# A change to a kernel

A Trainium2 kernel in raw Bass. Each change is traced through the code before it is run; then its result is given, and at the end why.

## The inputs

From the reference program:

~~~python
D_MODEL = 2048
BATCH = 1
SEQ = 512
DEPTH = 1
D_MIX = D_MODEL
WIDTH_A = D_MIX // 2
WIDTH_B = D_MIX - WIDTH_A
CHUNK = 128
HEADS_A = 8
DH_A = WIDTH_A // HEADS_A
HEADS_B = 16
DH_B = WIDTH_B // HEADS_B
Q_BLOCK = 128
EPS = 1e-6
SPLIT_SIZES = (WIDTH_A, WIDTH_A, WIDTH_A, WIDTH_B, WIDTH_B, WIDTH_B, WIDTH_B, HEADS_B)
D_IN = sum(SPLIT_SIZES)
DEPTH_2 = 2
GRID_W = 64
CTX_LEN = 256
GLA_HEADS = 4
GLA_DK = 256
GLA_DV = 256
GLA_KEY_W = GLA_HEADS * GLA_DK
GLA_VAL_W = GLA_HEADS * GLA_DV
GLA_GATE_RANK = 16
GLA_TAU = 16.0
GLA_CHUNK = 64
CONV_W = D_MODEL // 2
CONV_K = 3
POOL_W = D_MODEL
POOL_WINDOWS = (2, 4, 8, 16)
POOL_GROUP = POOL_W // len(POOL_WINDOWS)
E_SIZES = (GLA_KEY_W, GLA_VAL_W, GLA_GATE_RANK, GLA_GATE_RANK, GLA_KEY_W, GLA_VAL_W,
           CONV_W, CONV_W, CONV_W, CONV_W)
E_IN = sum(E_SIZES)
E_STATE_COLS = GLA_KEY_W + GLA_VAL_W + 2 * GLA_GATE_RANK
E_MIX = GLA_VAL_W + CONV_W
O_IN = 2 * POOL_W
LN_EPS = 1e-5
_drawn_inputs = setup_inputs
def setup_inputs(seed=0):
    out = dict(first_inputs(seed))
    for name, value in second_inputs(seed + 1).items():
        if name != "x":
            out[name + "_2"] = value
    return out
def setup_inputs(seed=0):
    import zlib
    import numpy as np
    out = dict(_drawn_inputs(seed))
    spreads = {}
    factors = {'b_ada': 4.917,
     'ln_v_b': 8.0,
     'ctx_2': 8.0,
     'c_ctx_2': 8.0,
     'b_ada_2': 6.424,
     'w_gate_f_2': 8.0,
     'b_gate_f_2': 8.0,
     'w_gate_b_2': 8.0,
     'b_gate_b_2': 8.0,
     'gla_norm_w_2': 47.913,
     'pool_scale_2': 46.305}
    for name, (base, spread) in spreads.items():
        noise = np.random.default_rng([zlib.crc32(name.encode()), seed]).standard_normal(out[name].shape)
        drawn = base * np.exp(spread * noise) if base else spread * noise
        out[name] = jnp.asarray(drawn.astype(out[name].dtype))
    for name, factor in factors.items():
        out[name] = (out[name] * factor).astype(out[name].dtype)
    return out
~~~

## The kernel

This version passes the check below. Parts that the changes do not touch are left out, as marked.

~~~python
import numpy as np
import concourse.bass as bass
from concourse import mybir
P = 128
D = 2048
S = 512
SC = 256
KT = D // P
GC = 512
NT = S // P
NTC = SC // P
EPS, LN_EPS = 1e-6, 1e-5
ALPHA = float(np.float32(4.0 ** 0.25))
TAU = 16.0
HEADS_A, HEADS_B, DH_B = 8, 16, 64
# ... lines 16 to 53 left out
        g.append(dict(name="pool", i=i, n=4, w=f"w_pool_2.{i}", col=0, width=GC, mode="T", operand=6,
                      kt=4, tile0=4 * i, tok=S, part=None))
    add("wo3", "w_out_o_2", 0, 4, "T", 7)
    first = {}
    kc = 0
# ... lines 59 to 71 left out
GROUPS, FIRST, CHUNKS = plan()
DVE_EVAC = ("wo1", "wo2", "wo3", "xp", "pool")
N_START = 8
VEC = {}
# ... lines 76 to 78 left out
    VEC[_n] = _at
# ... lines 80 to 86 left out
assert KT in [T_HEAD + sum(T_LEVEL[:n + 1]) for n in range(len(LEVELS))]
# ... lines 88 to 125 left out
TMP = 0
AT_X_TOK, AT_START, AT_WS_RAW = 0, 8192, 16384
AT_RSTD_X, AT_PARK = 6144, 6656
START_RING, SLABS, SLAB = 6, 4, 4
AT_VA, AT_K, AT_V, AT_WST, AT_BS, AT_F, AT_FQ = 2048, 6144, 10240, 14336, 15360, 16384, 16896
AT_NEGF, AT_LOGIT, AT_PT, AT_OTOK, AT_QST, AT_KST = 2048, 3072, 4096, 5120, 14336, 15360
AT_XRES, AT_SQ, AT_RSTD, AT_SUM, AT_QSUM = 2048, 4096, 8192, 12544, 13568
AT_MR, AT_SHIFT, AT_MEAN, AT_MSQ = 6144, 6656, 7168, 7680
# ... lines 134 to 141 left out
AT_OUT = 8704
ARENA = 17408
class Build:
    def __init__(self, nc, A, out):
        self.nc, self.A, self.out = nc, A, out
# ... lines 147 to 149 left out
        self.op_hi = sb("op_hi", [P, KT, S], f32r)
        self.op_lo = sb("op_lo", [P, KT, S], f32r)
        self.Y = sb("Y", [P, KT, S])
        self.w_raw = sb("w_raw", [P, RAW, 2, GC])
        self.w_hi = sb("w_hi", [P, RING, GC], f32r)
        self.w_lo = sb("w_lo", [P, RING, GC], f32r)
        self.a_raw = sb("a_raw", [P, 2, 2, GC])
# ... lines 157 to 159 left out
        self.vec = sb("vec", [P, NVEC])
        self.mod = sb("mod", [P, 144 + 32])
        self.bf = sb("bf", [P, 1])
        self.small = sb("small", [P, 96])
        self.eps = sb("eps", [P, 1])
        self.arena = sb("arena", [P, ARENA])
        self.ps = nc.alloc_psum_tensor("ps", [P, 8, GC], f32)
        c = self.const
        self.ident, self.ones = c[:, 0:P], c[:, P:2 * P]
# ... lines 169 to 175 left out
        self.c_sp = nc.dram_tensor("conv_spill", (P, 2 * GLA_HEADS, 4 * S), f32, kind="Internal").ap()
# ... lines 177 to 182 left out
    def at(self, word, *shape):
        n = 1
        for k in shape:
            n *= k
        assert word + n <= ARENA, (word, shape)
        v = self.arena[:, word:word + n]
        if len(shape) == 2:
            v = v.rearrange("p (a b) -> p a b", a=shape[0])
        if len(shape) == 3:
            v = v.rearrange("p (a b c) -> p a b c", a=shape[0], b=shape[1])
        return v
    def sem(self, name):
        if name not in self.sems:
            self.sems[name] = self.nc.alloc_semaphore(name)
        return self.sems[name]
# ... lines 198 to 209 left out
def ordinal(n):
    return sum(x["part"] is not None for x in GROUPS[:n])
# ... lines 212 to 216 left out
def sync_program(B, sp):
    A, sem, at = B.A, B.sem, B.at
# ... lines 219 to 239 left out
            sp.wait_ge(sem("part_tile"), 2 * (m - START_RING) + 2)
# ... lines 241 to 245 left out
    def weights(n, m, r=0):
# ... lines 247 to 252 left out
        if by_blocks(g):
            block, half = divmod(m, 2)
# ... lines 255 to 262 left out
    def modulation(n, m):
# ... lines 264 to 266 left out
        src = A["w_ada"][0] if part < 12 else A["w_ada_2"][(part - 12) // 12]
        src = src.rearrange("(k p) n -> p k n", p=P)
# ... lines 269 to 272 left out
            sp.wait_ge(sem("part_tile"), KT * o + 2 * m - 2)
# ... lines 274 to 276 left out
        before = n and GROUPS[n - 1]["part"] is not None
# ... lines 278 to 286 left out
                sp.wait_ge(sem("scaled"), 4 * (n != FIRST["ek"]) + m + 1)
# ... lines 288 to 337 left out
    def beside_store(k, i):
        sp.wait_ge(sem("beside_left"), i * 8 + (4 * k + 8))
        rows = B.c_sp[:, 2 * i + k, :] if isinstance(i, int) else \
            B.c_sp[:, bass.ds(i * 2 + k, 1), :].rearrange("p o w -> p (o w)")
        sp.dma_start(rows, B.a_raw[:, :, :, :].rearrange("p a b c -> p (a b c)")).then_inc(sem("beside_stored"), 16)
    def head_turn(i):
        g = GROUPS[FIRST["beside"]]
        for m in range(KT):
# ... lines 346 to 348 left out
            cols = slice(col, col + GC) if isinstance(i, int) else bass.ds(i * 2 * GC + col, GC)
# ... lines 350 to 362 left out
    def state_in():
        sp.wait_ge(sem("states_spilled"), 16)
        sp.wait_ge(sem("gates_cleared"), 2)
        head_loads(0)
    def conv_loads(i, m):
# ... lines 368 to 372 left out
        if 0 <= j < 8:
            if j >= CONV_SLOTS:
                sp.wait_ge(sem("conv_done"), j - CONV_SLOTS + 1)
            src = B.c_sp.rearrange("p (v h) (t s) -> p v (h t) s", v=4, t=4)
# ... lines 377 to 380 left out
    sp.dma_start(at(AT_BS, 1, HEADS_A * P)[:, 0, :],
                 A["b_s"].rearrange("o h t -> o (h t)").to_broadcast([P, HEADS_A * P])).then_inc(sem("bs_in"), 16)
    names = [x["name"] for x in GROUPS]
    for n, name in enumerate(names):
# ... lines 385 to 399 left out
        if name == "f":
            sp.wait_ge(sem("op_tile"), KT)
            sp.wait_ge(sem("va_used"), 4 * SLABS)
            for r, v in enumerate(("ln_v_g", "ln_v_b")):
                sp.dma_start(at(TMP, 2, 1024)[:, r, :], A[v].to_broadcast([P, 1024])).then_inc(sem("ln_rows_in"), 16)
        if name == "q" and g["i"] == 0:
            sp.wait_ge(sem("f_summed"), 1)
            sp.dma_start(B.f_sp, B.arena[96:112, AT_F:AT_F + S]).then_inc(sem("f_spilled"), 16)
            sp.wait_ge(sem("f_spilled"), 16)
# ... lines 409 to 414 stand in the diff
            sp.dma_start(at(AT_CTOK, NTC, D), A["ctx_2"][0].rearrange("(n p) d -> p n d", p=P)).then_inc(sem("ctx_in"), 16)
# ... lines 416 to 427 stand in the diff
        sp.dma_start(dst[32:33, d, :], B.A[b][0:1, cols]).then_inc(signal, 16)
N_ROW_LOADS = 12
LAG = 3
def pool_program(B, pool):
    nc, sem, at = B.nc, B.sem, B.at
    pool.wait_ge(sem("acc_step"), 6)
    for b in range(4 * SLABS):
# ... lines 435 to 437 left out
        pool.dma_start(B.w_raw[:, b % RAW, :, :],
                       B.weight(GROUPS[g])[:, kt:kt + 2, GROUPS[g]["col"]:GROUPS[g]["col"] + GC])\
# ... lines 440 to 442 left out
    for h in range(HEADS_B):
        rows, others = (slice(DH_B * (x % 2), DH_B * (x % 2 + 1)) for x in (h, h + 1))
# ... lines 445 to 448 left out
        nc.gpsimd.tensor_copy(queries[rows, h % 2, :], B.Y[rows, 8 + h // 2, :])
# ... lines 450 to 456 left out
    nc.gpsimd.memset(B.small[0:1, 95:96], 0.0).then_inc(sem("gates_cleared"), 1)
    pool.wait_ge(sem("states_out"), 1)
    nc.gpsimd.memset(at(AT_WG, 1, 512)[0:33, 0, :], 0.0)
    nc.gpsimd.drain()
# ... lines 461 to 466 stand in the diff
    loads = 0
    def vector(name, src):
        nonlocal loads
        k, n = VEC[name], src.shape[0]
        while n:
            r, q = divmod(k, P)
            m = min(n, P - q)
            act.dma_start(rows[q:q + m, r, :], src[0:m, :]).then_inc(sem("rows_in"), 16)
            loads += 1
            k, n = k + m, n - m
            src = src[m:, :] if n else src
    cut = lambda a: a.rearrange("(k p) -> k p", p=P)
    vector("c", cut(A["c"][0]))
    vector("c2", cut(A["c_2"][0]))
    vector("cc", cut(A["c_ctx_2"]))
    vector("norm_g", cut(A["norm_g"][0]))
# ... lines 483 to 492 left out
def scalar_program(B, act):
    nc, sem, at, ps, Y = B.nc, B.sem, B.at, B.ps, B.Y
    ACT = mybir.ActivationFunctionType
    f32 = mybir.dt.float32
    Act = nc.scalar.activation
    def high_tile(c, width):
# ... lines 499 to 501 left out
        if c >= RING:
            act.wait_ge(sem("w_used"), c - RING + 1)
        Act(B.w_hi[:, c % RING, 0:width], B.w_raw[:, raw, c % 2, 0:width], ACT.Copy).then_inc(sem("hi_done"), 1)
    def step(n, t):
        c, k, width = GROUPS[n]["kc"], GROUPS[n]["kt"], GROUPS[n]["width"]
        after = GROUPS[n + 1]["width"] if n + 1 < len(GROUPS) else 0
# ... lines 508 to 511 left out
    def ahead(n):
        c, k, width = GROUPS[n]["kc"], GROUPS[n]["kt"], GROUPS[n]["width"]
        after = GROUPS[n + 1]["width"] if n + 1 < len(GROUPS) else 0
        if k == KT and after == width and not early(n) and not split_behind(n, 0) \
                and GROUPS[n]["name"] not in ("wo1", "ck", "cv", "wo2", "wo3"):
            with act.Fori(0, 2) as r:
                for t in range(c + 4, c + 12):
# ... lines 519 to 521 left out
                    act.wait_ge(sem("w_used"), r * 8 + (t - RING + 1))
                    Act(B.w_hi[:, t % RING, 0:width], B.w_raw[:, raw, t % 2, 0:width],
                        ACT.Copy).then_inc(sem("hi_done"), 1)
        else:
            for t in range(early(n), k):
# ... lines 527 to 532 stand in the diff
                context_beside(n, t)
    def split_beside(n, t):
        g = GROUPS[n]
# ... lines 536 to 547 left out
    def high_operand(k):
        Act(B.op_hi[:, k, :], Y[:, k, :], ACT.Copy).then_inc(sem("op_high"), 1)
# ... lines 550 to 557 left out
            high_tile(GROUPS[n]["kc"] + 4 + t, GC)
# ... lines 559 to 564 left out
    def split_hi(operand, src, tok=S, tiles=KT, ready=None):
        if operand:
            last = max(x["kc"] + x["kt"] for x in GROUPS if x["operand"] == operand - 1)
            act.wait_ge(sem("w_used"), last)
        for t in range(tiles):
            Act(B.op_hi[:, t, 0:tok], src(t), ACT.Copy).then_inc(sem("op_high"), 1)
            if 4 <= t < 4 + early(first_use(operand)):
                step(first_use(operand), t - 4)
    def context_operand(k):
        last_host = FIRST["wo1"] + (2 if k < 12 else 3)
        act.wait_ge(sem("part_taken"), ordinal(last_host))
# ... lines 576 to 578 left out
        act.wait_ge(sem("w_used"), GROUPS[FIRST["wo1"] + 3]["kc"] + k + 1)
        x = at(TMP, 4, S)[:, k % 4, 0:SC]
        Act(x, context_slot(ps, k), ACT.Identity, scale=B.mod[:, 160 + k:161 + k], bias=B.mod[:, 144 + k:145 + k])\
# ... lines 582 to 584 left out
    def from_mod(operand, tok=S, m=None):
        def src(t):
# ... lines 587 to 597 left out
        act.wait_ge(sem("variance"), 1)
# ... lines 599 to 601 left out
        Act(r, r, ACT.Exp, scale=-0.5).then_inc(sem("deviation"), 1)
# ... lines 603 to 612 left out
    def context_beside(n, t):
# ... lines 614 to 620 left out
            act.wait_ge(sem("variance"), 2)
# ... lines 622 to 624 left out
            Act(at(AT_RSTD, S), at(AT_RSTD, S), ACT.Exp, scale=-0.5).then_inc(sem("deviation"), 1)
        for d, at_tile in enumerate((6, 14)):
# ... lines 627 to 633 left out
            if place == (("ck", 0, 8), ("ck", 1, 0))[d]:
                nc.scalar.drain()
                Act(tc[:, d, :], tc[:, d, :], ACT.Ln, bias=1.0).then_inc(sem("ctx_log"), 1)
        for d, at_tile in enumerate((7, 11)):
            if place == ("ck", 1, at_tile):
# ... lines 639 to 641 left out
                Act(pair(d, 1), context_banks(ps, 1), ACT.Exp, scale=1.0 / TAU).then_inc(sem("ctx_decays"), 1)
        if g["name"] == "cv" and not g["i"] and t in (1, 4, 7, 10):
            j = t // 3
            act.wait_ge(sem("normed"), j + 1)
            for k in range(4 * j, 4 * j + 4):
                scale = B.vec[:, VEC["final_g"] + k:VEC["final_g"] + k + 1]
                last = Act(Y[:, k, :], Y[:, k, :], ACT.Copy, scale=scale)
            last.then_inc(sem("scaled"), 1)
        states = at(AT_STO, 8, GC)
        if place == ("cv", 1, 9):
            act.wait_ge(sem("ctx_states"), 1)
            Act(states[:, 0:2, :], ps[:, 0:2, :], ACT.Copy)
            Act(states[:, 2:4, :], ps[:, 6:8, :], ACT.Copy).then_inc(sem("states_out"), 1)
        if place == ("ek", 0, 12):
            act.wait_ge(sem("ctx_states"), 2)
            Act(states[:, 4:8, :], ps[:, 4:8, :], ACT.Copy).then_inc(sem("states_out"), 1)
    def group_squares(n, t):
        g = GROUPS[n]
        if g["name"] not in ("wo2", "wo3") or t != (SHIFTED_AT + 2 if g["i"] == 1 else SHIFTED_AT) or not g["i"]:
            return
        k, j = ("wo2", "wo3").index(g["name"]), g["i"] - 1
# ... lines 663 to 665 left out
        Act(at(AT_SQ, 2048), Y[:, 4 * j:4 * j + 4, :].rearrange("p a b -> p (a b)"),
            ACT.Square).then_inc(sem("tile_squared"), 1)
    def last_square(k, b):
# ... lines 669 to 674 stand in the diff
        Act(r, r, ACT.Ln, bias=B.eps[:, 0:1])
        nc.scalar.drain()
        Act(r, r, ACT.Exp, scale=-0.5).then_inc(sem("deviation"), 1)
    def stream_gain(k, t):
        g, b = (VEC[v] + 16 * k + t for v in ("ln_g", "ln_b"))
        return Act(Y[:, t, :], Y[:, t, :], ACT.Identity, scale=B.vec[:, g:g + 1], bias=B.vec[:, b:b + 1])
    def normed_operand():
        n = first_use(5)
        act.wait_ge(sem("w_used"), GROUPS[n]["kc"])
        for t in range(KT):
            act.wait_ge(sem("tile_normed"), t + 1)
# ... lines 686 to 688 left out
            Act(x, Y[:, t, :], ACT.Identity, scale=B.mod[:, 112 + t:113 + t], bias=B.mod[:, 96 + t:97 + t])
            nc.scalar.drain()
            Act(B.op_hi[:, t, :], x, ACT.Copy).then_inc(sem("op_high"), 1)
            if t >= 4:
# ... lines 693 to 695 left out
                if t % 4 == 3:
                    last.then_inc(sem("scaled"), 1)
        for t in range(12, KT):
            last = stream_gain(0, t)
        last.then_inc(sem("scaled"), 1)
# ... lines 701 to 704 left out
    Act(B.vec[:, 0:48], B.vec[:, 0:48], ACT.Silu).then_inc(sem("vec_ready"), 1)
    for t in range(KT):
        act.wait_ge(sem("turned"), t + 1)
        Act(Y[:, t, :], ps[:, 1 + t % 4, :], ACT.Copy).then_inc(sem("x_turned"), 1)
    norm()
    for slab in range(SLABS):
        for t in range(SLAB):
            k = SLAB * slab + t
            act.wait_ge(sem("modulated"), k + 1)
            Act(B.op_hi[:, k, :], slab_input(B, slab)[:, t, :], ACT.Copy).then_inc(sem("op_high"), 1)
    for c in range(4):
        high_tile(c, GROUPS[FIRST["f"]]["width"])
    for n, g in enumerate(GROUPS):
# ... lines 718 to 745 left out
            act.wait_ge(sem("w_used"), g["kc"] + g["kt"])
# ... lines 747 to 760 left out
        if name == "q":
            if i == 0:
                act.wait_ge(sem("spilled"), 16)
            Act(Y[:, 8 + 4 * i:12 + 4 * i, :], banks, ACT.Copy, scale=DH_B ** -0.5).then_inc(free, 1)
        if name == "k":
            Act(at(AT_K, 8, S)[:, 4 * i:4 * i + 4, :], banks, ACT.Copy).then_inc(free, 1)
        if name == "v":
            Act(at(AT_V, NT, 1024)[:, :, i * GC:(i + 1) * GC], banks, ACT.Copy).then_inc(free, 1)
# ... lines 769 to 781 left out
        if name == "cr":
            Act(B.arena[0:32, AT_RC:AT_RC + SC], ps[0:32, bank, 0:SC], ACT.Copy).then_inc(free, 1)
        if name == "ck":
            Act(at(AT_KC, NTC, 1024)[:, :, i * GC:(i + 1) * GC], ps[:, bank:bank + 2, :], ACT.Copy).then_inc(free, 1)
        if name == "cv":
            Act(at(AT_VC, NTC, 1024)[:, :, i * GC:(i + 1) * GC], ps[:, bank:bank + 2, :], ACT.Copy).then_inc(free, 1)
            if i == 1:
                from_mod(3)
        if name == "r":
            act.wait_ge(sem("gates_cleared"), 2)
            Act(B.arena[0:32, AT_RT:AT_RT + S], ps[0:32, bank, :], ACT.Copy).then_inc(free, 1)
        if name == "ek":
            act.wait_ge(sem("spilled"), 80)
            Act(Y[:, 4 * i:4 * i + 4, :], banks, ACT.Copy).then_inc(free, 1)
        if name == "eq":
            Act(Y[:, 8 + 4 * i:12 + 4 * i, :], banks, ACT.Copy, scale=DK ** -0.5).then_inc(free, 1)
        if name == "ev":
            Act(at(AT_VE, NT, 1024)[:, :, i * GC:(i + 1) * GC], banks, ACT.Copy).then_inc(free, 1)
        if name == "gt":
            Act(at(AT_GATE, KT, S)[:, 4 * i:4 * i + 4, :], banks, ACT.Silu).then_inc(free, 1)
        if name == "egb" and i == 1:
            act.wait_ge(sem("mixer_out"), 2)
# ... lines 804 to 831 stand in the diff
    return MOD_OPERANDS[operand]
UNITS = NT * HEADS_B
def attention_scalar(B, act):
    nc, sem, at, ps, Y = B.nc, B.sem, B.at, B.ps, B.Y
    ACT = mybir.ActivationFunctionType
    Act = nc.scalar.activation
    logit, p_t = at(AT_LOGIT, 2, S), at(AT_PT, 2, S)
    kc = GROUPS[FIRST["ua"]]["kc"]
# ... lines 840 to 842 left out
    def high_to(tiles):
        nonlocal made
        while made < tiles:
# ... lines 846 to 848 left out
            act.wait_ge(sem("w_used"), c - RING + 1)
            Act(B.w_hi[:, c % RING, :], B.w_raw[:, c // 2 % RAW, c % 2, :], ACT.Copy).then_inc(sem("hi_done"), 1)
            made += 1
    def pair_out(q):
        act.wait_ge(sem("o_turned"), q + 3)
        Act(Y[:, 8 + q, :], ps[:, 6, :], ACT.Copy).then_inc(sem("o_taken"), 1)
    for u in range(UNITS + 1):
        if u < UNITS:
            w = P * (u % 4 + 1)
            act.wait_ge(sem("logits"), u + 9)
            Act(logit[:, u % 2, 0:w], logit[:, u % 2, 0:w], ACT.Exp, bias=B.small[:, 8 + u % 2:9 + u % 2],
                accum_out=B.small[:, 16 + u % 16:17 + u % 16]).then_inc(sem("probs"), 1)
        if u >= 11 and u % 8 == 3:
            pair_out((u - 11) // 8)
        if u >= 1:
# ... lines 864 to 866 left out
            Act(p_t[:, (u - 1) % 2, 0:w], ps[:, 6, 0:w], ACT.Copy).then_inc(sem("p_taken"), 1)
        high_to(min(u + 3, UNITS + 4))
        if u % 16 == 15:
            turn = u // 16
            act.wait_ge(sem("w_used"), kc + KT * (turn + 1))
            act.wait_ge(sem("tmp_free"), turn + 1)
# ... lines 873 to 883 left out
    nc, sem, at, ps, Y = B.nc, B.sem, B.at, B.ps, B.Y
    ACT = mybir.ActivationFunctionType
    Act = nc.scalar.activation
# ... lines 887 to 890 left out
    kc = GROUPS[first]["kc"]
# ... lines 892 to 894 left out
    act.wait_ge(sem("part_tile"), KT * ordinal(first))
# ... lines 896 to 903 left out
                act.wait_ge(sem("w_used"), i * 32 + (c - RING + 1))
# ... lines 905 to 907 left out
            act.wait_ge(sem("w_used"), i * 32 + (kc + KT * (k + 1)))
# ... lines 909 to 921 left out
        Act(tmp, tmp, ACT.Exp, scale=-1.0)
# ... lines 923 to 959 left out
        Act(at(AT_R, 1, S), at(AT_R, 1, S), ACT.Exp, scale=-0.5).then_inc(sem("o_deviation"), 1)
# ... lines 961 to 963 left out
def tensor_program(B, pe):
    nc, sem, at, ps, Y = B.nc, B.sem, B.at, B.ps, B.Y
    f32 = mybir.dt.float32
    mm = nc.tensor.matmul
    def turn(out, src, rows=P):
        return nc.tensor.transpose(out, src, B.ident[0:rows, 0:rows])
# ... lines 970 to 975 left out
    def block_products(g, n, slot, t, low, taken=None):
        block, quarter = divmod(t, 4)
        if taken is not None:
            pe.wait_ge(sem("part_taken"), taken)
        dst = ps[:, 4 * (n % 2) + block, :]
        pieces = [(4 * quarter + k, slice(k * P, (k + 1) * P)) for k in range(4)]
        for k, cols in pieces:
            mm(dst, B.w_hi[:, slot, cols], B.op_hi[:, k, :], start=k == 0, stop=False)
        for k, cols in pieces:
            mm(dst, B.w_hi[:, slot, cols], B.op_lo[:, k, :], start=False, stop=False)
        pe.wait_ge(sem("lo_done"), low)
        for k, cols in pieces:
            last = mm(dst, B.w_lo[:, slot, cols], B.op_hi[:, k, :], start=False, stop=k == KT - 1)
        return last
    def tile_products(g, n, slot, t, low, taken=None, left=None):
# ... lines 991 to 994 left out
        hi, lo = B.w_hi[:, slot, :], B.w_lo[:, slot, :]
        if g["mode"] == "T":
            w, tok = g["width"], g["tok"]
            blocks = [(j, min(P, w - j * P)) for j in range((w + P - 1) // P)]
            for j, m in blocks:
# ... lines 1000 to 1005 left out
                cols = slice(j * P, j * P + m)
# ... lines 1007 to 1014 left out
        else:
            for j in range(g["tok"] // P):
                if j == 3 and taken is not None:
                    pe.wait_ge(sem("part_taken"), taken)
                rows = slice(j * P, j * P + P)
# ... lines 1020 to 1023 left out
            pe.wait_ge(sem("lo_done"), low)
# ... lines 1025 to 1027 left out
    def group(n, r=None):
# ... lines 1029 to 1041 left out
        for t in range(g["kt"]):
            pe.wait_ge(sem("hi_done"), c(g["kc"] + t + 1, 32))
            if by_blocks(g):
                pe.wait_ge(sem("op_tile"), KT * (g["operand"] + 1))
                block_products(g, n, (g["kc"] + t) % RING, t, g["kc"] + t + 1, taken if t == 12 else None)\
                    .then_inc(sem("w_used"), 1)
                last_sums(g["name"] == "wo3", t)
            else:
                pe.wait_ge(sem("op_high"), KT * g["operand"] + g["tile0"] + t + 1)
                tile_products(g, n, (g["kc"] + t) % RING, t, c(g["kc"] + t + 1, 32), taken if t == 0 else None)\
                    .then_inc(sem("w_used"), 1)
            if g["name"] in ("wo2", "wo3") and g["i"] == 1 and t == SHIFT_AT:
                pe.wait_ge(sem("shift_added"), ("wo2", "wo3").index(g["name"]) + 1)
                mm(ps[:, 4 * ((n + 1) % 2) + 2, :], B.ones, at(AT_SUM, S), start=True, stop=True)\
                    .then_inc(sem("shift_summed"), 1)
            context_beside(n, t)
            if hook and t == (11 if g["name"] == "cr" else 5):
                o = ordinal(n)
                pe.wait_ge(sem("part_tile"), c(KT * o, 2 * KT))
# ... lines 1061 to 1066 stand in the diff
        if t == 11:
            pe.wait_ge(B.bank_free[(n - 1) % 2], (n - 1) // 2 + 1)
# ... lines 1069 to 1074 stand in the diff
            if b == 3:
                last.then_inc(sem("summed"), 1)
            pe.wait_ge(sem("tile_squared"), 7 * k + 4 + b)
            last = mm(ps[:, bank + 1, :], B.ones, at(AT_SQ, 4, S)[:, b, :], start=False, stop=b == 3)
            if b == 3:
                last.then_inc(sem("squares_summed"), 1)
    def norm_squares():
        sqr = at(AT_SQ, 2, 4, S)
        for j in range(4):
            pe.wait_ge(sem("squared"), j + 1)
            for t in range(4):
                last = mm(ps[:, 7, :], B.ones, sqr[:, j % 2, t, :], start=j + t == 0, stop=j + t == 6)
            last.then_inc(sem("squares_summed"), 1)
    def context_logits(d):
        if d == 0:
            pe.wait_ge(B.bank_free[FIRST["cr"] % 2], FIRST["cr"] // 2 + 1)
            pe.wait_ge(sem("part_taken"), ordinal(FIRST["cr"]))
            pe.wait_ge(sem("variance"), 2)
# ... lines 1093 to 1168 left out
    rows = Y[:, 15, :].rearrange("p (r c) -> p r c", c=P)
    pe.wait_ge(sem("rows_in"), 16 * N_ROW_LOADS)
# ... lines 1171 to 1173 left out
        last = turn(ps[:, 0, r * P:r * P + k], rows[0:k, r, :], k)
# ... lines 1175 to 1182 left out
        last.then_inc(sem("turned"), 1)
    pe.wait_ge(sem("ws_in"), 16)
    for h in range(HEADS_A):
        last = turn(ps[:, 5 + h // 4, h % 4 * P:(h % 4 + 1) * P], at(AT_WS_RAW, HEADS_A, P)[:, h, :])
# ... lines 1187 to 1193 left out
            pe.wait_ge(sem("variance"), 1)
# ... lines 1195 to 1242 left out
    o = ordinal(F["beside"])
    pe.wait_ge(sem("part_taken"), o - 1)
    pe.wait_ge(sem("part_tile"), KT * o)
# ... lines 1246 to 1251 left out
    run(F["xp"] + 2, 1)
    run(F["gt"], 1)
    run(F["gt"] + 2, 1)
# ... lines 1255 to 1269 stand in the diff
    for n in (FIRST["v"], FIRST["v"] + 1):
        pe.wait_ge(B.bank_free[n % 2], n // 2 + 1)
    o = ordinal(FIRST["v"] + 2)
    pe.wait_ge(sem("part_taken"), o - 1)
    pe.wait_ge(sem("part_tile"), KT * o)
    reduce_parts((o - 1) % 2, ps[:, 7, :]).then_inc(sem("part_summed"), 1)
    pe.wait_ge(sem("value_normed"), 2)
    for h in range(HEADS_A):
        if h == HEADS_A - 1:
            pe.wait_ge(sem("part_taken"), o)
        for b in range(NT):
            last = mm(ps[:, h, b * P:(b + 1) * P], at(AT_VA, NT, 1024)[:, b, h * P:(h + 1) * P],
# ... lines 1282 to 1288 left out
def attention_tensor(B, pe, tile_products):
    nc, sem, at, ps, Y = B.nc, B.sem, B.at, B.ps, B.Y
    mm = nc.tensor.matmul
    keys, v = at(AT_K, 8, S), at(AT_V, NT, 1024)
    logit, p_t, o_tok = at(AT_LOGIT, 2, S), at(AT_PT, 2, S), at(AT_OTOK, 2, NT, P)
    kc = GROUPS[FIRST["ua"]]["kc"]
    def tile(s):
        turn, t = divmod(s, KT)
        pe.wait_ge(sem("hi_done"), kc + s + 1)
        def left(bank):
            pe.wait_ge(sem("gate_left"), 4 * turn + bank + 1)
        tile_products(GROUPS[FIRST["ua"] + turn], 0, (kc + s) % RING, t, kc + s + 1, left=left if t == 0 else None)\
            .then_inc(sem("w_used"), 1)
# ... lines 1302 to 1340 left out
def gla_tensor(B, pe, tile_products):
    nc, sem, at, ps = B.nc, B.sem, B.at, B.ps
    mm = nc.tensor.matmul
# ... lines 1344 to 1349 left out
    kc = GROUPS[FIRST["beside"]]["kc"]
    with pe.Fori(0, GLA_HEADS) as i:
        used = 0
# ... lines 1353 to 1361 left out
                    .then_inc(sem("w_used"), 1)
# ... lines 1363 to 1380 left out
        for n in range(len(LEVELS)):
# ... lines 1382 to 1385 left out
            for b in range(NT):
                block = slice(b * P, (b + 1) * P)
# ... lines 1388 to 1414 left out
        for a in range(2):
            cols = slice(a * P, (a + 1) * P)
# ... lines 1417 to 1428 left out
def vector_program(B, dve):
    nc, sem, at, ps, Y = B.nc, B.sem, B.at, B.ps, B.Y
    ALU, AX = mybir.AluOpType, mybir.AxisListType
    f32 = mybir.dt.float32
    V = nc.vector
# ... lines 1434 to 1436 left out
            dve.wait_ge(sem("w_used"), c - RING + 1)
        V.tensor_tensor(B.w_lo[:, c % RING, 0:width], B.w_raw[:, c // 2 % RAW, c % 2, 0:width],
                        B.w_hi[:, c % RING, 0:width].bitcast(f32), ALU.subtract).then_inc(sem("lo_done"), 1)
    def part_tile(n, t):
# ... lines 1441 to 1450 left out
            dve.wait_ge(sem("part_tile"), KT * o + t)
# ... lines 1452 to 1458 left out
        last.then_inc(sem("part_tile"), 1)
    def step(n, t):
        g = GROUPS[n]
        after = GROUPS[n + 1]["width"] if n + 1 < len(GROUPS) else 0
# ... lines 1463 to 1466 left out
            low_tile(g["kc"] + 4 + t, g["width"])
        elif after:
            low_tile(g["kc"] + 4 + t, after)
# ... lines 1470 to 1480 left out
        after = GROUPS[n + 1]["width"] if n + 1 < len(GROUPS) else 0
        before = GROUPS[n - 1]["part"] if n else None
# ... lines 1483 to 1488 left out
                    dve.wait_ge(sem("w_used"), r * 8 + (x - RING + 1))
# ... lines 1490 to 1511 left out
        V.scalar_tensor_tensor(out=v[:, :, 1:], in0=u[:, :, :-1], scalar=tap[0], in1=v[:, :, 1:],
                               op0=ALU.mult, op1=ALU.add)
        V.drain()
        V.scalar_tensor_tensor(out=v[:, :, :-1], in0=u[:, :, 1:], scalar=tap[2], in1=v[:, :, :-1],
                               op0=ALU.mult, op1=ALU.add)
# ... lines 1517 to 1524 left out
    def put_part(part, sums, col):
        bias = B.vec[:, VEC["b_ada"] + 4 * part:VEC["b_ada"] + 4 * part + 4]
# ... lines 1527 to 1530 left out
    def split_lo(t, src, tok=S, signal=True):
# ... lines 1532 to 1535 left out
    def modulate(operand, shift, scale, src, tok=S, ready=None):
        if operand:
            dve.wait_ge(sem("w_used"), last_use(operand - 1))
# ... lines 1539 to 1584 left out
            V.drain()
            V.tensor_tensor(s, s, x[:, 2:4, :], ALU.add)
        V.drain()
# ... lines 1588 to 1593 stand in the diff
            return
        k, i = ("wo2", "wo3").index(g["name"]), g["i"]
        if i == 1 and t == SHIFTED_AT:
            shift, y = at(AT_SHIFT, 1, S), Y[:, 0:4, :]
            dve.wait_ge(sem("shift_summed"), k + 1)
            V.tensor_scalar(shift[:, 0, :], ps[:, 4 * ((n + 1) % 2) + 2, :], -1.0 / GC, None, ALU.mult)
# ... lines 1600 to 1603 left out
        if i and t == SQUARED_AT:
# ... lines 1605 to 1610 left out
            if i == 3 and not k:
                b, gain = (B.vec[:, VEC[v]:VEC[v] + 16] for v in ("ln_b", "ln_g"))
                shift, scale = B.mod[:, 96:112], B.mod[:, 112:128]
                V.tensor_tensor(B.small[:, 72:88], b, scale, ALU.mult)
                V.drain()
                V.tensor_tensor(shift, shift, B.small[:, 72:88], ALU.add)
                V.tensor_tensor(scale, scale, gain, ALU.mult)
                V.drain()
        if t == (5 if by_blocks(g) else SCALED_AT):
            residual_scaled(k + 1, i)
        if by_blocks(g) and t in (6, 8, 12):
            block = (6, 8, 12).index(t)
# ... lines 1623 to 1640 stand in the diff
    def norm_tiles(first, count):
        y = Y[:, first:first + count, :]
        V.tensor_tensor(y, y, at(AT_RSTD, 1, S).to_broadcast([P, count, S]), ALU.mult)
        V.drain()
        V.tensor_tensor(y, y, at(AT_MR, 1, S).to_broadcast([P, count, S]), ALU.subtract)
        V.drain().then_inc(sem("tile_normed"), count)
    def normed_operand():
        n = first_use(5)
        norm_tiles(0, 1)
        norm_tiles(1, 1)
# ... lines 1651 to 1669 left out
    def stream_added(n, only=None):
# ... lines 1671 to 1693 left out
            dve.wait_ge(sem("w_used"), GROUPS[m]["kc"] + KT)
# ... lines 1695 to 1699 left out
            V.tensor_scalar(at(AT_RSTD, S), ps[:, 7, :], 1.0 / D, EPS, ALU.mult, ALU.add).then_inc(sem("variance"), 1)
        for j, chunk_at in enumerate(((0, 7), (0, 11), (1, 6), (1, 12))):
            if place == ("ck",) + chunk_at:
                dve.wait_ge(sem("deviation"), 2)
# ... lines 1704 to 1736 left out
    def slab_columns(slab):
        dve.wait_ge(sem("start_summed"), slab + 1)
        k = SLAB * slab
        bias = B.vec[:, VEC["b_ada"]:VEC["b_ada"] + 32].rearrange("p (v c) -> p v c", v=2)[:, :, k:k + SLAB]
# ... lines 1741 to 1743 left out
        V.scalar_tensor_tensor(out=B.mod[:, 16 + k:16 + k + SLAB], in0=B.mod[:, 16 + k:16 + k + SLAB], scalar=1.0,
                               in1=B.vec[:, VEC["norm_g"] + k:VEC["norm_g"] + k + SLAB], op0=ALU.add, op1=ALU.mult)
# ... lines 1746 to 1789 left out
                    .then_inc(sem("variance"), 1)
            if kt == 14:
                dve.wait_ge(sem("deviation"), 1)
# ... lines 1793 to 1809 left out
    def scaled(m):
# ... lines 1811 to 1814 left out
                dve.wait_ge(sem("scaled"), 4 * (m - 1) + t // 4 + 1)
# ... lines 1816 to 1819 left out
    for n, g in enumerate(GROUPS):
# ... lines 1821 to 1838 left out
            dve.wait_ge(sem("w_used"), g["kc"] + g["kt"])
# ... lines 1840 to 1862 left out
        if name in ("q", "k") and (name, i) != ("q", 0):
            dve.wait_ge(sem("ln_rows_in"), 32)
            row = at(TMP, 2, 1024)[:, (name == "k"):(name == "k") + 1, :]
# ... lines 1866 to 1902 left out
        if name in ("wo1", "wo2", "wo3"):
            k = ("wo1", "wo2", "wo3").index(name)
            if name == "wo1" and i == 3:
                context_low(KT - 2)
                context_low(KT - 1)
                continue
# ... lines 1909 to 1914 stand in the diff
                V.drain()
                s = at(AT_SUM, 2, S)
                V.tensor_tensor(s, Y[:, 0:2, :], Y[:, 2:4, :], ALU.add)
# ... lines 1918 to 1922 left out
                add_tiles(AT_SUM, Y[:, 4 * i:4 * i + 4, :])
            if k and i == 3:
                statistics(k - 1)
# ... lines 1926 to 1935 stand in the diff
            dve.wait_ge(sem("spilled"), 80 + 16 * (i + 1))
            V.drain()
            pool_vector(B, dve, i, banks, free, lambda t: step(n + 1, t))
        if name == "pool":
# ... lines 1940 to 1943 left out
            for t in range(4):
                f = 4 * i + t
                last = V.scalar_tensor_tensor(out=Y[:, f, :], in0=ps[:, bank + t, :],
                                              scalar=B.vec[:, VEC["pool_s"] + f:VEC["pool_s"] + f + 1],
# ... lines 1948 to 1951 left out
def attention_vector(B, dve):
    nc, sem, at, ps, Y = B.nc, B.sem, B.at, B.ps, B.Y
    ALU, AX = mybir.AluOpType, mybir.AxisListType
    V = nc.vector
    logit, neg_f, f_col, o_tok = at(AT_LOGIT, 2, S), at(AT_NEGF, 2, S), at(AT_FQ, NT, HEADS_B), at(AT_OTOK, 2, NT, P)
    kc = GROUPS[FIRST["ua"]]["kc"]
# ... lines 1958 to 1961 left out
    def low_to(tiles):
        nonlocal made
        while made < tiles:
            c = kc + made
            dve.wait_ge(sem("hi_done"), c + 1)
            dve.wait_ge(sem("w_used"), c - RING + 1)
# ... lines 1968 to 1971 left out
    def gated(turn):
        i = turn % 2
        dve.wait_ge(sem("tmp_full"), turn + 1)
# ... lines 1975 to 2012 left out
    nc, sem, at, ps, Y = B.nc, B.sem, B.at, B.ps, B.Y
    ALU = mybir.AluOpType
    V = nc.vector
# ... lines 2016 to 2022 left out
    kc = GROUPS[FIRST["beside"]]["kc"]
# ... lines 2024 to 2031 left out
                dve.wait_ge(sem("w_used"), i * 32 + (c - RING + 1))
# ... lines 2033 to 2194 left out
def constants():
    i = np.arange(P)
    row, col = i[:, None], i[None, :]
# ... lines 2198 to 2211 left out
def kernel(**inputs):
# ... lines 2213 to 2217 left out
    A, feeds = {}, {}
    for name, a in arrays.items():
        feeds[f"in_{name}"] = a
        A[name] = nc.dram_tensor(f"in_{name}", a.shape, mybir.dt.from_np(a.dtype), kind="ExternalInput").ap()
# ... lines 2222 to 2224 left out
~~~

## The check

Each version is built for the chip and then run in the instruction-level simulator with its race detector on. The run must end, and the outputs must be finite and agree with the reference within bounds. A version can fail by a data race, a semaphore race, a deadlock, NaN or inf, wrong values, a read of memory that it has not written, or a refusal by the build. The simulator fills memory that was never written with NaN and refuses most reads of bytes that still belong to an earlier tile.

## Change 1, to the kernel above

~~~diff
--- before.py
+++ after.py
@@ -409,6 +409,8 @@
             for b in range(NT):
                 sp.dma_start(at(AT_FQ, NT, HEADS_B)[:, b, :],
                              B.f_sp[:, b * P:(b + 1) * P].rearrange("h p -> p h")).then_inc(sem("f_cols_in"), 16)
+        if name == "wo3" and g["i"] == 0:
+            rank_loads(B, sp)
         if name in ("wo1", "wo2", "wo3") and not by_blocks(g):
             residual(n)
         if name == "wo1" and g["i"] == 2:
@@ -416,12 +418,24 @@
         if name == "cr":
             sp.wait_ge(sem("gates_cleared"), 1)
             gate_weights(B, sp, at(AT_WGC, 2, 1024), slice(0, 1024), sem("ctx_gates_in"))
-    for j in range(4):
-        sp.wait_ge(sem("out_rows"), j + 1)
+    for m in range(8):
+        j, t = m // 2, m % 2 * 2
+        sp.wait_ge(sem("out_even"), m + 1)
+        sp.wait_ge(sem("out_odd"), m + 1)
         cols = slice(j * GC, (j + 1) * GC)
-        sp.dma_start(B.out[0].rearrange("(t p) d -> p t d", p=P)[:, :, cols], at(AT_OUT, NT, D)[:, :, cols])\
-            .then_inc(sem("out_done"), 16)
-    sp.wait_ge(sem("out_done"), 64)
+        sp.dma_start(B.out[0].rearrange("(t p) d -> p t d", p=P)[:, t:t + 2, cols],
+                     at(AT_OUT, NT, D)[:, t:t + 2, cols]).then_inc(sem("out_done"), 16)
+    sp.wait_ge(sem("out_done"), 128)
+def rank_raw(B):
+    return B.a_raw[:, :, :, :].rearrange("p a b c -> p (a b c)")
+def rank_rows(B):
+    return B.op_hi[:, 0:4, :].rearrange("p a b -> p (a b)")
+def token_rows(B, low):
+    return (B.w_lo if low else B.w_hi)[:, 0, :]
+def rank_loads(B, sp):
+    sp.wait_ge(B.sem("gates_cleared"), 3)
+    for row, name in ((0, "ln_g_2"), (32, "ln_g_2"), (64, "ln_b_2"), (96, "ln_b_2")):
+        sp.dma_start(rank_raw(B)[row:row + 1, :], B.A[name][1:2, :]).then_inc(B.sem("rows_in"), 16)
 def gate_weights(B, sp, dst, cols, signal):
     for d, (w, b) in enumerate((("w_gate_f_2", "b_gate_f_2"), ("w_gate_b_2", "b_gate_b_2"))):
         sp.dma_start(dst[16 * d:16 * d + 16, d, :], B.A[w][0][:, cols]).then_inc(signal, 16)
@@ -461,6 +475,8 @@
     nc.gpsimd.memset(B.arena[32:33, AT_RT:AT_RT + S], 1.0)
     nc.gpsimd.drain()
     nc.gpsimd.memset(B.small[0:1, 95:96], 0.0).then_inc(sem("gates_cleared"), 1)
+    pool.wait_ge(sem("part_tile"), KT * ordinal(len(GROUPS)))
+    nc.gpsimd.memset(rank_raw(B), 0.0).then_inc(sem("gates_cleared"), 1)
 def row_loads(B, act):
     A, sem = B.A, B.sem
     rows = B.Y[:, 15, :].rearrange("p (r c) -> p r c", c=P)
@@ -527,6 +543,8 @@
                 step(n, t)
                 split_beside(n, t)
                 group_squares(n, t)
+                if GROUPS[n]["name"] == "wo3" and GROUPS[n]["i"] == 3 and t == 15:
+                    rank_high(GROUPS[n]["kc"] + 13)
                 if by_blocks(GROUPS[n]) and t in (10, 11, 13):
                     last_square(GROUPS[n]["name"] == "wo3", (10, 11, 13).index(t))
                 stream_squares(n, t)
@@ -669,6 +687,25 @@
         act.wait_ge(sem("squares_added"), 3 * k + 3)
         act.wait_ge(sem("centred"), 7 * k + 4 + b)
         Act(at(AT_SQ, 4, S)[:, b, :], Y[:, 12 + b, :], ACT.Square).then_inc(sem("tile_squared"), 1)
+    def rank_high(used):
+        act.wait_ge(sem("rows_in"), 16 * N_ROW_LOADS + 64)
+        act.wait_ge(sem("w_used"), used + 1)
+        Act(B.op_hi[:, 4, :], rank_raw(B)[:, 0:S], ACT.Copy, scale=0.0)
+        Act(rank_rows(B), rank_raw(B), ACT.Copy).then_inc(sem("end_by_scalar"), 1)
+    def token_roots():
+        hi, log, root = token_rows(B, 0), at(AT_RSTD, S), at(AT_MR, S)
+        act.wait_ge(sem("end_by_vector"), VECTOR_END["mean_ready"])
+        Act(hi[0:64, :], at(AT_MEAN, S)[0:64, :], ACT.Copy, scale=-1.0)\
+            .then_inc(sem("end_by_scalar"), 1)
+        act.wait_ge(sem("variance"), 4)
+        Act(log, log, ACT.Ln, bias=B.eps[:, 0:1]).then_inc(sem("end_by_scalar"), 1)
+        nc.scalar.drain()
+        Act(hi[64:128, :], log[64:128, :], ACT.Exp, scale=0.5)
+        Act(root[64:128, :], log[64:128, :], ACT.Exp, scale=0.5).then_inc(sem("end_by_scalar"), 1)
+        act.wait_ge(sem("turned"), KT + 1)
+        Act(B.small[:, 0:4], ps[:, LOG_BANK, :].rearrange("p (t s) -> p t s", s=P)[:, :, 0], ACT.Exp, scale=-0.5)\
+            .then_inc(sem("end_by_scalar"), 1)
+        nc.scalar.drain()
     def deviation(k):
         act.wait_ge(sem("variance"), k + 3)
         r = at(AT_RSTD, S)
@@ -804,28 +841,27 @@
             last_tiles(4)
         if name in ("wo2", "wo3") and i == 3:
             last_square(name == "wo3", 3)
-            deviation(name == "wo3")
+            if name == "wo3":
+                token_roots()
+            else:
+                deviation(0)
         if name == "wo2" and i == 3:
             normed_operand()
         if name == "pool" and i == 3:
             act.wait_ge(free, n // 2 + 1)
             last_tiles(7)
-    def out_taken(j):
-        for t in range(NT):
-            k = 4 * j + t
-            act.wait_ge(sem("out_turned"), k + 1)
-            Act(at(AT_OUT, NT, D)[:, t, j * GC:(j + 1) * GC], ps[:, OUT_BANK + k % 4, :], ACT.Copy)\
-                .then_inc(sem("out_taken"), 1)
-        nc.scalar.drain().then_inc(sem("out_rows"), 1)
-    for j in range(4):
-        for t in range(4 * j, 4 * j + 4):
-            act.wait_ge(sem("tile_normed"), KT + t + 1)
-            last = stream_gain(1, t)
-        last.then_inc(sem("scaled"), 1)
-        if j:
-            out_taken(j - 1)
-    out_taken(3)
+    for k in range(0, 16, 2):
+        j, t = divmod(k, NT)
+        act.wait_ge(sem("out_turned"), k + 1)
+        Act(at(AT_OUT, NT, D)[:, t, j * GC:(j + 1) * GC], ps[:, out_bank(k), :], ACT.Copy, scale=B.small[:, t:t + 1])\
+            .then_inc(sem("out_even"), 1)
 OUT_BANK = 4 * ((len(GROUPS) - 1) % 2)
+LOG_BANK = 4 - OUT_BANK
+SCALAR_END = dict(rank_high=1, mean_high=2, log_ready=3, root=4, token_deviation=5)
+VECTOR_END = dict(gained=(1, 2, 3, 6), rank_low=5, mean_ready=7, token_rows=8)
+OUT_BANKS = (LOG_BANK + 2, LOG_BANK + 3, OUT_BANK, OUT_BANK + 1, OUT_BANK + 2, OUT_BANK + 3, LOG_BANK + 1)
+def out_bank(k):
+    return OUT_BANKS[k % 7]
 CONV_AT = [(0, 9), (0, 12), (0, 15), (1, 1), (1, 4), (1, 7), (1, 10), (1, 13)]
 MOD_OPERANDS = {0: 0, 2: 16, 3: 32}
 def modulated(operand):
@@ -1061,6 +1097,23 @@
                 pe.wait_ge(B.bank_free[(n - 1) % 2], c((n - 1) // 2 + 1, 1))
                 reduce_parts((o - 1) % 2, ps[:, 4 * ((n + 1) % 2) + 3, :],
                              2 if ctx_part(GROUPS[n - 1]["part"]) else 1).then_inc(sem("part_summed"), 1)
+    def out_turns(k):
+        j, t = divmod(k, NT)
+        pe.wait_ge(sem("end_by_vector"), VECTOR_END["gained"][j])
+        if k >= 7:
+            pe.wait_ge(sem("out_odd" if k % 2 == 0 else "out_even"), (k - 7) // 2 + 1)
+        zeros = B.op_hi[:, 4, :]
+        mm(ps[:, out_bank(k), :], zeros[:, 0:P], zeros, start=True, stop=False)
+        for q in range(4):
+            src = at(AT_XRES, 4, S)[:, q, :] if j == 3 else Y[:, 4 * j + q, :]
+            mm(ps[:, out_bank(k), q * P:(q + 1) * P], src[:, t * P:(t + 1) * P], B.ident, start=False, stop=False)
+    def out_rank(k):
+        j, t = divmod(k, NT)
+        for low in (0, 1):
+            rows = token_rows(B, low)[:, t * P:(t + 1) * P]
+            last = mm(ps[:, out_bank(k), :], rows,
+                      rank_rows(B)[:, j * GC:(j + 1) * GC], start=False, stop=low == 1)
+        last.then_inc(sem("out_turned"), 1)
     def last_sums(k, t):
         n = FIRST[("wo2", "wo3")[k]] + 3
         bank = 4 * ((n + 1) % 2)
@@ -1069,6 +1122,8 @@
             pe.wait_ge(sem("squares_added"), 3 * k + 3)
             mm(ps[:, bank, :], B.ones, at(AT_SUM, S), start=True, stop=False)
             mm(ps[:, bank + 1, :], B.ones, at(AT_QSUM, S), start=True, stop=False)
+        if k and t == 15:
+            out_turns(0)
         for b in {12: (0,), 13: (1,), 14: (2,), 15: (3,)}.get(t, ()):
             pe.wait_ge(sem("centred"), 7 * k + 4 + b)
             last = mm(ps[:, bank, :], B.ones, Y[:, 12 + b, :], start=False, stop=b == 3)
@@ -1255,15 +1310,21 @@
     for i in range(4):
         group(F["pool"] + i)
     run(F["wo3"], 2)
-    for j in range(4):
-        pe.wait_ge(sem("scaled"), 4 * 2 + j + 1)
-        for t in range(NT):
-            k = 4 * j + t
-            if k >= 4:
-                pe.wait_ge(sem("out_taken"), k - 3)
-            for q in range(4):
-                last = turn(ps[:, OUT_BANK + k % 4, q * P:(q + 1) * P], Y[:, 4 * j + q, t * P:(t + 1) * P])
-            last.then_inc(sem("out_turned"), 1)
+    for k in range(1, 5):
+        out_turns(k)
+    pe.wait_ge(sem("end_by_scalar"), SCALAR_END["log_ready"])
+    for t in range(NT):
+        last = turn(ps[:, LOG_BANK, t * P:(t + 1) * P], at(AT_RSTD, S)[:, t * P:(t + 1) * P])
+    last.then_inc(sem("turned"), 1)
+    out_turns(5)
+    out_turns(6)
+    pe.wait_ge(sem("end_by_vector"), VECTOR_END["rank_low"])
+    pe.wait_ge(sem("end_by_vector"), VECTOR_END["token_rows"])
+    for k in range(7):
+        out_rank(k)
+    for k in range(7, 16):
+        out_turns(k)
+        out_rank(k)
 def mixer_tensor(B, pe, reduce_parts):
     nc, sem, at, ps, Y = B.nc, B.sem, B.at, B.ps, B.Y
     mm = nc.tensor.matmul
@@ -1588,6 +1649,30 @@
     def add_pair(sums):
         s = at(sums, 2, S)
         V.tensor_tensor(s[:, 0, :], s[:, 0, :], s[:, 1, :], ALU.add)
+    def out_gain(f):
+        g = VEC["ln_g"] + 16 + f
+        dst = Y[:, f, :] if f < 12 else at(AT_XRES, 4, S)[:, f - 12, :]
+        return V.tensor_scalar(dst, Y[:, f, :], B.vec[:, g:g + 1], None, ALU.mult)
+    def rank_low(row):
+        dve.wait_ge(sem("end_by_scalar"), SCALAR_END["rank_high"])
+        rows = rank_rows(B)[row:row + 1, :]
+        V.tensor_tensor(rows, rank_raw(B)[row:row + 1, :], rows.bitcast(f32), ALU.subtract)\
+            .then_inc(sem("end_by_vector"), 1)
+    def token_lows():
+        hi, lo = token_rows(B, 0), token_rows(B, 1)
+        dve.wait_ge(sem("end_by_scalar"), SCALAR_END["mean_high"])
+        V.scalar_tensor_tensor(out=lo[0:64, :], in0=at(AT_MEAN, S)[0:64, :], scalar=-1.0,
+                               in1=hi[0:64, :].bitcast(f32), op0=ALU.mult, op1=ALU.subtract)
+        dve.wait_ge(sem("end_by_scalar"), SCALAR_END["root"])
+        V.tensor_tensor(lo[64:128, :], at(AT_MR, S)[64:128, :], hi[64:128, :].bitcast(f32),
+                        ALU.subtract).then_inc(sem("end_by_vector"), 1)
+    def out_scaled():
+        dve.wait_ge(sem("end_by_scalar"), SCALAR_END["token_deviation"])
+        for k in range(1, 16, 2):
+            j, t = divmod(k, NT)
+            dve.wait_ge(sem("out_turned"), k + 1)
+            V.tensor_scalar(at(AT_OUT, NT, D)[:, t, j * GC:(j + 1) * GC], ps[:, out_bank(k), :],
+                            B.small[:, t:t + 1], None, ALU.mult).then_inc(sem("out_odd"), 1)
     def statistics_beside(n, t):
         g = GROUPS[n]
         if g["name"] not in ("wo2", "wo3"):
@@ -1623,18 +1708,32 @@
             dve.wait_ge(sem("w_used"), g["kc"] + 4 * block + 4)
             V.drain()
             stream_added(n, block)
+            if k and block == 2:
+                V.drain()
+                for f in range(15):
+                    last = out_gain(f)
+                    if f % 4 == 3:
+                        last.then_inc(sem("end_by_vector"), 1)
+                rank_low(32)
+                rank_low(96)
     def statistics(k):
         n = FIRST[("wo2", "wo3")[k]] + 3
         bank = 4 * ((n + 1) % 2)
         mean, msq, r = (at(w, S) for w in (AT_MEAN, AT_MSQ, AT_RSTD))
         dve.wait_ge(sem("summed"), k + 1)
         V.tensor_scalar(mean, ps[:, bank, :], 1.0 / D, None, ALU.mult)
-        V.drain()
+        if k:
+            V.drain().then_inc(sem("end_by_vector"), 1)
+        else:
+            V.drain()
         V.tensor_tensor(msq, mean, mean, ALU.mult)
         V.drain()
         dve.wait_ge(sem("squares_summed"), 8 + k + 1)
         V.scalar_tensor_tensor(out=r, in0=ps[:, bank + 1, :], scalar=1.0 / D, in1=msq,
                                op0=ALU.mult, op1=ALU.subtract).then_inc(sem("variance"), 1)
+        if k:
+            token_lows()
+            return
         dve.wait_ge(sem("deviation"), k + 3)
         V.tensor_tensor(at(AT_MR, S), mean, r, ALU.mult)
         V.drain()
@@ -1909,6 +2008,8 @@
             last = stream_added(n, 3 if by_blocks(g) else None)
             if k and i == 3:
                 V.drain().then_inc(free, 1)
+                if name == "wo3":
+                    out_gain(15).then_inc(sem("end_by_vector"), 1)
             else:
                 last.then_inc(free, 1)
             if k and i == 0:
@@ -1926,10 +2027,7 @@
             if name == "wo2" and i == 3:
                 normed_operand()
             if name == "wo3" and i == 3:
-                norm_tiles(0, 1)
-                norm_tiles(1, 1)
-                for t in range(2, KT, 2):
-                    norm_tiles(t, 2)
+                out_scaled()
         if name == "cv" and i == 1:
             modulate(3, 48, 64, y_tile, ready=scaled(1))
         if name == "xp":
~~~

### Trace

1. The diff in order.
- SP program: `rank_loads` at `wo3` i=0; eight output stores on `out_even`/`out_odd`, with `out_done` now 128.
- Helpers: `rank_raw` is `a_raw`, `rank_rows` is `op_hi[:, 0:4]`, `token_rows` is slot 0 of `w_hi`/`w_lo`. Rows 0, 32, 64, 96 of `a_raw` are loaded on `rows_in`.
- Pool: memset of `a_raw`, third `gates_cleared`.
- ACT: `rank_high` at `wo3` i=3, t=15, writes `op_hi[:, 0:5]`. `token_roots` replaces `deviation(1)`. The final loop takes even k. The banks become a ring of seven.
- PE: `out_turns`, `out_rank`, `out_turns(0)` inside `last_sums`, and a new tail.
- DVE: `out_gain` for f=0..14 plus `rank_low` at block 2, `out_gain(15)`, `token_lows`, and `out_scaled` for odd k.

2. `end_by_vector` by hand. At block 2 the loop `for f in range(15)` increments at f=3, 7, 11: values 1, 2, 3. `rank_low(32)` gives 4 and `rank_low(96)` gives 5. `out_gain(15)` gives 6, the drain in `statistics` 7, `token_lows` 8. The table `gained=(1, 2, 3, 6), rank_low=5, mean_ready=7, token_rows=8` agrees, all from one engine.

3. `end_by_scalar`: `rank_high` 1, mean copy 2, Ln 3, roots 4, `B.small` 5. These match `SCALAR_END`, again from one engine.

4. Row loads. Does the memset of `a_raw` collide with the four loads? SP waits `gates_cleared` 3, the Pool memset's own increment. The memset waits for all `part_tile`, the last use of `a_raw` by modulation. ACT waits `16 * N_ROW_LOADS + 64`, which is 12*16 + 4*16 = 256, the total of all loads. No intermediate count is used in this wait. Closed.

5. Overwriting `op_hi[:, 0:5]`. The last group is taken by blocks: `block, quarter = divmod(t, 4)`. Tile t=12 has quarter 0 and reads k=0..3; t=13 has quarter 1 and reads 4..7; t=14 and t=15 read 8..15. `rank_high(kc + 13)` waits `w_used >= kc + 14`, which tile 13 delivers. The last reads of columns 0..4 are therefore over before ACT writes them. This direction is closed.

6. The other direction: who orders the new reads of `op_hi[:, 4, :]` after ACT's write? The writer is `Act(B.op_hi[:, 4, :], rank_raw(B)[:, 0:S], ACT.Copy, scale=0.0)`, with completion signalled by `end_by_scalar` 1 on the following instruction. The first reader is `out_turns(0)`, with `zeros = B.op_hi[:, 4, :]` as both operands of `mm(..., zeros[:, 0:P], zeros, start=True, stop=False)`. It is issued in `last_sums` under `if k and t == 15`.
- Its only wait for k=0 is `end_by_vector >= gained[0]`, which is 1. That increment is on `out_gain(3)`, before `rank_low`, and `rank_low` is where DVE waits for `end_by_scalar` 1. So value 1 implies nothing about `rank_high`.
- The branch `if k >= 7` is not taken.

7. Is there an indirect path? PE's earlier waits are:
- tile 15: `hi_done` and `lo_done` at kc+16. In `step`, tile kc+4+t is made at t, so tile 15 is made by t=11, on ACT and DVE alike, before `rank_high`.
- t=14: `tile_squared >= 7k+6`, produced by `last_square(k, 2)`, placed at ACT's t=13. `rank_high` sits at t=15, after it.
- t=15: the wait for `tile_squared` with b=3 follows `rank_high` on ACT, but in `last_sums` the call `out_turns(0)` stands before the `for b` loop that holds it. `centred` for b=3 comes after `rank_low` on DVE, and it too stands in that loop.
No wait on PE ahead of the zero matmul is met by anything ACT does at or after `rank_high`.

8. Could sequence make it harmless? ACT needs only tile 13, and PE must still run tiles 14 and 15, so in usual timing the zeros probably land first. But ACT also waits for the row loads, and PE does not wait for ACT. The Trainium skill's overview page says engines run in parallel and synchronise only through semaphores. If PE came first, it would read the old operand tile 4 as both factors and seed bank `LOG_BANK + 2` with a nonzero product. The access pair is unordered on every schedule.

9. Later zero reads: k=1..4 use the same line and wait at most for `gained[1]`=2, but they follow the b=3 waits in PE order. `tile_squared` b=3 is issued by ACT after `rank_high`, so those are covered. k=0 alone is exposed.

10. Banks. Ring order is LOG+2, LOG+3, OUT..OUT+3, LOG+1. The t=11 wait on the previous group's `bank_free` covers LOG+2 and LOG+3. OUT, +1, +2 are read by DVE before its value 1. OUT+3 at k=5 follows `log_ready`, which follows vector 7, after block 3 was taken. LOG+1 at k=6 follows the variance that was read from it.

11. Ring reuse: k=7 waits `out_even` 1 (user 0), k=8 `out_odd` 1 (user 1), k=9 `out_even` 2 (user 2), k=15 `out_even` 5 (user 8). All match. SP's m=7 needs 8 of each, and each queue supplies 8.

12. Arithmetic: rows 0 and 32 carry the high and low gain against minus the mean, and rows 64 and 96 the bias against the root; scaling by exp(-0.5 log) restores the layer norm. `B.small[:, 0:4]` is written before scalar 5, which DVE waits for. No wrong value here if the zeros are zero.

13. Weighing: counts, banks and algebra hold. The ACT write of `op_hi[:, 4, :]` and the PE read in `out_turns(0)` have no semaphore between them. The race detector is expected to report that pair, before any value check.

Verdict before the run: it fails with a data race (chance of passing: 10 in 100).

### Result

The version failed with a data race.

~~~text
RaceCondition: Single-core race (core 0)
READ(op_hi) without proper synchronization with prior op WRITE(op_hi) which is Activation instruction #1499, but this READ is only synchronized with Activation instructions through #1498.
Prior Instruction I-5487 : ACT Activation wait:S[w_used]>=894 out=[dt.float32r@op_hi_set+2048:[[8192, 128], [1, 512]]] in=[dt.float32@a_raw_set:[[2048, 128], [1, 512]], 0, 0, 0] func=ActivationFunctionType.Copy 
Current Instruction I-25697 :  PE Matmult wait:S[end_by_vector]>=1 out=[dt.float32@ps_set+1024:[[4096, 128], [1, 512]]] in=[dt.float32r@op_hi_set+2048:[[8192, 128], [1, 512]], dt.float32r@op_hi_set+2048:[[8192, 128], [1, 128]]] start_tensor_calc=True stop_tensor_calc=False tile_size=(128, 128) tile_position=(0, 0) 
~~~

## Trying a fix

Step 6 found it: Activation #1499, I-5487, is `rank_high`'s scaled write of `op_hi[:, 4, :]` at offset 2048. I-25697 is the zero matmul of `out_turns(0)`, holding only `end_by_vector` 1. PE needs `end_by_scalar` 1 first; `k=0` alone lacks that order.

~~~diff
--- before.py
+++ after.py
@@ -1124,4 +1124,5 @@
             mm(ps[:, bank + 1, :], B.ones, at(AT_QSUM, S), start=True, stop=False)
         if k and t == 15:
+            pe.wait_ge(sem("end_by_scalar"), SCALAR_END["rank_high"])
             out_turns(0)
         for b in {12: (0,), 13: (1,), 14: (2,), 15: (3,)}.get(t, ()):
~~~

`end_by_scalar` 1 sits on the ACT instruction after the zero write, so PE now reads tile 4 only after both writes. `rank_high` needs tile 13 and the row loads, neither of which waits for `out_turns(0)`, so no cycle appears. Later turns inherit the order in PE's queue. The remaining risk is a second fault in the new tail that this race hid; the counts and banks in the trace speak against one. Chance of passing: 85 in 100.

The patched version passed the check.

The run confirms that the added wait closes the reported race and that no second fault stood behind it in this check; the patched version was not run on a chip. The patch cures the fault. PE gives up starting `out_turns(0)` beside ACT's copy to `rank_rows(B)`. The squares sum for b=3 behind it already had to follow that copy, through `tile_squared`. Calling `out_turns(0)` below the `for b` loop would also order the read, by the `tile_squared` wait for b=3.

## Why change 1 failed

The rule is from the overview page of the Trainium skill: engines are independent and only semaphores order them. Before the change `last_sums` read nothing of `op_hi`, and the block products that do read it stand behind the `op_tile` wait in `group`.

A chip has the same gap: if PE came first, it would multiply old operand data into the bank. ACT may write once tile 13 is done, and PE still has tiles 14 and 15 before the read, but nothing makes ACT finish first, and the row loads can delay it.

The trace in hindsight. The forecast before the run was right. Step 6 decided it, and step 7 removed the indirect paths. The bank `ps_set+1024` is 2 x 512, bank 2, which fits `LOG_BANK + 2` with `LOG_BANK` 0.

Recounted, these hold: 16*12 + 64 = 256; `gained` 1, 2, 3, 6; `w_used` 894 gives kc 880; k=15 waits for `out_even` 5.

Step 4 (the last use of `a_raw`), step 7 (the `step` schedule and where `centred` rises) and step 10 (part of the bank reads) rest on left-out lines. The pass of the patched version settles for the check the doubts on banks, counts and arithmetic.

To carry over. When a change adds a constant tile written by one engine and read by another, check the first reader separately: a wait on a third engine covers the write only if that engine's increment is itself ordered after the write, directly or through other waits, and a wait placed below the read does not help.
